# A change to a kernel

A Trainium2 kernel in raw Bass. Each change is traced through the code before it is run; then its result is given, and at the end why.

## The inputs

From the reference program:

~~~python
D_MODEL = 1024
BATCH = 1
SEQ = 128
DEPTH = 2
DEC_BATCH = 1
DEC_SEQ = 256
PAST_LEN = 128
GRID_W = 64
EPS = 1e-6
ATT_HEADS = 8
ATT_KV_HEADS = 2
HEAD_DIM = 64
ATT_GROUP = ATT_HEADS // ATT_KV_HEADS
ATT_W = ATT_HEADS * HEAD_DIM
KV_W = ATT_KV_HEADS * HEAD_DIM
ATT_COLS = ATT_W + 2 * KV_W
WINDOW = 128
BLK = 128
ROPE_BASE = 10000.0
RW_HEADS = 4
RW_HD = 64
RW_W = RW_HEADS * RW_HD
RW_W_RANK = 32
RW_A_RANK = 32
RW_G_RANK = 64
RW_COLS = 3 * RW_W + RW_W_RANK + RW_A_RANK + RW_G_RANK
RW_DECAY_SCALE = 0.606531
RW_GN_EPS = 64e-5
SSD_HEADS = 4
SSD_HD = 64
SSD_W = SSD_HEADS * SSD_HD
SSD_GROUPS = 2
SSD_STATE = 64
SSD_CONV_K = 3
SSD_CONV_DIM = SSD_W + 2 * SSD_GROUPS * SSD_STATE
SSD_CHUNK = 128
SSD_COLS = SSD_W + SSD_CONV_DIM + SSD_HEADS
IN_COLS = ATT_COLS + RW_COLS + SSD_COLS
MIX_W = ATT_W + RW_W + SSD_W
N_EXPERTS = 16
N_GROUPS = 4
EXP_PER_GROUP = N_EXPERTS // N_GROUPS
TOP_K = 2
D_FF = 256
MOE_BLK = 128
kernel_name = 'hybrid_diffusion_prefix_trunk_step'
~~~

The reference program's inputs, by name, type and shape:

~~~text
x_prompt: float32 [1, 128, 1024]
x_sample: float32 [1, 256, 1024]
cache_k: float32 [1, 2, 128, 2, 64]
cache_v: float32 [1, 2, 128, 2, 64]
state_rwkv: float32 [1, 2, 2, 4, 64, 64]
state_ssd: float32 [1, 2, 2, 4, 64, 64]
c: float32 [1, 1024]
c_ctx: float32 [1024]
w_mod: float32 [2, 1024, 6144]
b_mod: float32 [2, 6144]
norm1_w: float32 [2, 1024]
norm2_w: float32 [2, 1024]
w_in: float32 [2, 1024, 2436]
w_out: float32 [2, 1024, 1024]
q_norm_w: float32 [2, 64]
k_norm_w: float32 [2, 64]
attn_sink: float32 [2, 8]
rw_mu: float32 [2, 2, 896]
rw_w0: float32 [2, 2, 256]
rw_w_up: float32 [2, 2, 32, 256]
rw_a0: float32 [2, 2, 256]
rw_a_up: float32 [2, 2, 32, 256]
rw_g_up: float32 [2, 64, 256]
rw_k_k: float32 [2, 256]
rw_k_a: float32 [2, 256]
rw_r_k: float32 [2, 4, 64]
rw_ln_w: float32 [2, 256]
rw_ln_b: float32 [2, 256]
ssd_conv_w: float32 [2, 3, 512]
ssd_conv_b: float32 [2, 512]
ssd_dt_bias: float32 [2, 2, 4]
ssd_a_log: float32 [2, 2, 4]
ssd_d: float32 [2, 4]
ssd_norm_w: float32 [2, 256]
router_w: float32 [1024, 16]
router_bias: float32 [16]
exp_gate: float32 [2, 16, 1024, 256]
exp_up: float32 [2, 16, 1024, 256]
exp_down: float32 [2, 16, 256, 1024]
~~~

## The kernel

This version passes the check below. Parts that the changes do not touch are left out, as marked.

~~~python
import concourse.bass as bass
from concourse import mybir
from contextlib import ExitStack
DEPTH = 2
P = 128
D = 1024
KT = D // P
TILES = 3
COL = [0, P + 1, 2 * P + 1]
W = 3 * P + 1
LAT = COL[1]
TILE_COLUMNS = [(0, LAT), (LAT, COL[2]), (COL[2], W)]
SEGMENTS = [(0, 0, P), (1, LAT, W)]
# ... lines 14 to 17 left out
UQ, UK, UV, UR, URK, URV, ULORA, UZ, UX, UB, UC, UDT = 0, 4, 5, 6, 8, 10, 12, 13, 15, 17, 18, 19
# ... lines 19 to 21 left out
DT_ROWS = 64
# ... lines 23 to 40 left out
MOD_PLACES = ["start", "norm1", "sc0", "sc2", "pv1", "pv2", "rw", "rw2", "rw3", "ssd", "gate", "norm2", "rows", "held", "tail"]
MOD_AT = {(0, "start"): 1, (0, "norm1"): 3, (0, "sc0"): 1, (0, "sc2"): 1, (0, "pv1"): 1, (0, "pv2"): 1,
          (0, "rw"): 1, (0, "rw2"): 1, (0, "rw3"): 1, (0, "ssd"): 1, (0, "gate"): 1, (0, "norm2"): 1, (0, "tail"): 1,
          (1, "norm1"): 1, (1, "sc0"): 1, (1, "sc2"): 1, (1, "pv1"): 1, (1, "pv2"): 1, (1, "rw"): 1,
          (1, "rw3"): 1, (1, "ssd"): 1, (1, "gate"): 1}
# ... lines 46 to 59 left out
    for at in [(m, x) for m in range(DEPTH) for x in MOD_PLACES]:
# ... lines 61 to 73 left out
RW_BATCHES = [(0, 0), (0, 1), (1, 0), (2, 1), (2, 0), (1, 1)]
RW_STEPS = ["power1", "power2", "power3", "power4", "transpose", "cross0", "merge0", "cross1", "merge1"]
CHUNK = 64
CHUNKS = 2 * TILES
CONTEXT_STEPS = 2
def chunk_of(q, d):
    if q < CONTEXT_STEPS:
        return q if d == 0 else 1 - q
    return q if d == 0 else 7 - q
def batch_of(q, d):
    return RW_BATCHES.index((chunk_of(q, d) // 2, d))
def recurrence(q):
    out = [("values", q)]
    if q != 0:
        out.append(("carry", q))
    out += [("solve", q), ("state", q), ("output", q)]
    return out[:-2] + out[-1:] if q == CHUNKS - 1 else out
# ... lines 91 to 104 stand in the diff
    behind = {0: [], 2: [("factors", 0), ("factors", 1)] + recurrence(0) + recurrence(1),
              4: [("factors", 2), ("factors", 3)] + recurrence(2) + recurrence(3)}
    for first in (0, 2, 4):
        extra = behind[first]
        for n, step in enumerate(RW_STEPS):
            out += [(step, first)] + BESIDE.get((first, step), [])
# ... lines 111 to 117 stand in the diff
        if step[0] == "carry":
            out.append(("fill", "rw3"))
    return out
RW_ORDER = rw_order()
SSD_STATES = [(0, 0), (0, 1), (1, 0), (2, 1)]
# ... lines 123 to 126 left out
    at, out = 0, {}
# ... lines 128 to 136 left out
CONST_COLS, CONST_N = columns([
    ("ones", 128), ("ident", 128), ("bmod0", 48), ("bmod1", 48),
    ("n1_0", 8), ("n1_1", 8), ("n2_0", 8), ("n2_1", 8), ("eps", 1), ("eps_kk", 1), ("eps_gn", 1),
    ("ident64", 64), ("before", 128), ("router", 256), ("rbias", 16), ("rank16", 16), ("rank4", 4),
# ... lines 141 to 146 left out
OUT_COLUMNS = [(0, COL[2]), (COL[2], W)]
OUT_SEGMENTS = [[(0, 0, P), (1, LAT, COL[2])], [(1, COL[2], W)]]
# ... lines 149 to 159 left out
        for step in modulation_steps(l, place):
# ... lines 161 to 193 left out
        for step, t in ATT_STEPS:
# ... lines 195 to 206 left out
        for step, b in RW_ORDER:
# ... lines 208 to 321 left out
        for step, b in HELD_STEPS:
# ... lines 323 to 354 left out
def homes_of(stream, plan):
    order_of = {key: n for n, (key, _) in enumerate(plan)}
    last, number = [None] * len(HOMES), [0] * len(HOMES)
    home, before, count, early = [], [], [], set()
# ... lines 359 to 363 left out
        at = order_of[key[:3] + (0,) if key[0] == "out" else key]
# ... lines 365 to 396 left out
        last[i] = n
# ... lines 398 to 401 left out
        after = []
# ... lines 403 to 413 left out
    for l in range(DEPTH):
        first = [n for n in loads if stream[n][0][:2] == ("expert", l) and
                 (HOMES[home[n]][0] in ("sq", "hT", "ring") if before[n] is None else stream[before[n]][0][0] == "fixed")]
        at = sorted(loads.index(n) for n in first)
# ... lines 418 to 421 left out
        at = loads.index(next(n for n in loads if stream[n][0] == ("expert", l, STORED, 0)))
# ... lines 423 to 425 left out
def program(nc, a):
# ... lines 427 to 431 left out
    with ctx:
        def sb(name, n):
            return ctx.enter_context(nc.sbuf_tensor("sb_" + name, [P, n], fp32))
        def sem(name):
            return ctx.enter_context(nc.semaphore(name))
# ... lines 437 to 460 left out
        AREN = 14390
# ... lines 462 to 487 left out
        rw = [arena, 0, AREN]
# ... lines 489 to 493 left out
        S = [[carve(rw, 4, 64) for _ in range(2)] for _ in range(2)]
# ... lines 495 to 518 left out
        rw2 = [arena, reuse, AREN]
        tail = [u_flat, 0, 13 * (W + 2)]
        spare = [tmp, 0, 2 * W]
        g4 = [carve(rw2, 4, 4, 64) for _ in RW_BATCHES]
# ... lines 523 to 540 left out
        le = carve(ss, 8, W)
        ce = carve(ss, 8, 2 * P)
        decay_in = carve(ss, 4, 4)
        chunk_decay = carve(ss, 2, 4)
        assert ss[1] <= step_start
        ss = [arena, rw2[1], AREN]
        x_tm = carve(ss, TILES, 3 * P)
        h_mid = carve(ss, 4, 64)
        ss = [u_flat, UDT * (W + 2), U_TILES * (W + 2)]
        dtc = carve(ss, TILES, 2, DT_ROWS)
        ss = [arena, reuse, reuse + 2 * 1024]
        xdt = carve(ss, TILES, 2, 4, 64)
        ss = [arena, reuse + 2 * 1024, reuse + 6 * 1024]
        xdd = carve(ss, 4, 4, 64)
# ... lines 555 to 586 left out
        def C(name, rows=slice(0, P)):
            lo, hi = CONST_COLS[name]
            return consts[rows, lo:hi]
# ... lines 590 to 595 left out
        def bc(ap, dim, n):
            ap = ap.unsqueeze(dim)
            shape = list(ap.shape)
            shape[dim] = n
            return ap.broadcast_to(shape)
# ... lines 601 to 628 left out
        def read(*key):
            consumer = plan[index[key]][1]
            released[consumer] += 1
            assert read_no[key] == released[consumer], key
            return psum_read[consumer]
        def taken(eng, *key):
            eng.wait_ge(psum_read[plan[index[key]][1]], read_no[key])
# ... lines 636 to 642 left out
        def skip_reads(eng, consumer, l, b):
            first, end = block_groups(l, b)
            before = reads_before(consumer, first)
# ... lines 646 to 683 left out
        powers_ready = sem("powers_ready")
        matrices_ready = sem("matrices_ready")
        powers_plus_one = sem("powers_plus_one")
        cross_left_ready = sem("cross_left_ready")
# ... lines 688 to 690 left out
        silu_ready = sem("silu_ready")
        dt_parts = sem("dt_parts")
        cs_ready = sem("cs_ready")
        lat_decay_ready = sem("lat_decay_ready")
# ... lines 695 to 700 stand in the diff
        rw_mix_ready = sem("rw_mix_ready")
        zeros_set = sem("zeros_set")
        slots_cleared = sem("slots_cleared")
        assigned_ready = sem("assigned_ready")
# ... lines 705 to 721 left out
        def tokens_at(b):
            half = slice(0, SLOT) if b < EXPERTS else slice(SLOT, 2 * SLOT)
# ... lines 724 to 737 left out
        def _(sp):
# ... lines 739 to 797 left out
                        filled(sp, *stream[last][1])
                        sp.dma_start(consts[:, MIXER_CONSTS:MIXER_CONSTS + ITEM],
                                     a["consts"][:, MIXER_CONSTS:MIXER_CONSTS + ITEM]).then_inc(mixer_consts_loaded, 16)
                    load_item(stage_of(n), n, a["weights"][l * LAYER_ITEMS + where[2]])
            for t, (lo, hi) in enumerate(TILE_COLUMNS):
# ... lines 803 to 808 stand in the diff
            filled(pool, "u", 0, 3)
            pool.dma_start(x_slots.rearrange("(b p) c -> p b c", p=SLOT),
                           bc(o_flat[0:SLOT, 0:D], 1, BLOCKS)).then_inc(slots_cleared, 16)
            pool.dma_start(y_slots[STORED * SLOT:, :].rearrange("(b p) c -> p b c", p=SLOT),
                           bc(o_flat[0:SLOT, 0:D], 1, BLOCKS - STORED)).then_inc(slots_cleared, 16)
            for l in range(DEPTH):
# ... lines 815 to 824 stand in the diff
                pool.dma_start(shaped(a["new_ssd"][l], 4, 64), state_ssd[l]).then_inc(out_written, 16)
                pool.wait_ge(slots_cleared, 32)
                pool.wait_ge(rows_ready, l + 1)
                taken(pool, "hm", l, TILES - 1, 1)
                for k in range(2):
# ... lines 830 to 868 left out
                    for k, y in enumerate((y1, y2)):
                        c = k * TILES + t
                        pool.indirect_dma_start(y[:, t, :], None, y_slots,
                                                bass.IndirectOffsetOnAxis(rows[:, c:c + 1], 0))\
                            .then_inc(y_gathered[t], 16)
# ... lines 874 to 880 stand in the diff
            def next_item():
                n = items[0]
                where = stream[n][0]
                if where[0] == "expert" and where[2] >= EXPERTS:
                    ready = more_ready[where[1]][where[2] % 2 * EXPERT_ITEMS + where[3]]
# ... lines 886 to 965 left out
            def after_u(l, step):
                if step[:4] == "lora":
                    i = int(step[4])
                    parts = [("wl", (i // 2, i % 2), 0, 32), ("al", (i // 2, i % 2), 32, 64)]
# ... lines 970 to 1004 left out
                elif step == "dt_sums":
                    bank = open_bank(pe, "dts", l)
                    taken(pe, "u", l, U_PLACE[UDT])
                    mm(bank[0:DT_ROWS, 0:W], C("places"), u[:, UDT, 1:W + 1]).then_inc(psum_filled, 1)
                elif step == "rotation":
                    for i in range(5):
                        bank = open_bank(pe, "rope", l, i)
                        pe.wait_ge(qn_ready, 5 * l + i + 1)
                        mm(bank[:, 0:2 * P], C("rot"), qn[:, i, LAT:W]).then_inc(psum_filled, 1)
# ... lines 1014 to 1094 left out
            def ssd_step(l, step, k):
# ... lines 1096 to 1109 left out
                elif step == "ssd_tokens":
                    bank = open_bank(pe, "xt", l, k)
                    pe.wait_ge(silu_ready, l + 1)
# ... lines 1113 to 1115 left out
                elif step == "ssd_scores":
                    for g, p in enumerate(HALVES):
                        bank = open_bank(pe, "gt", l, k, g)
                        mm(bank[:, 0:P], u[p, UB, 1 + COL[k]:1 + COL[k] + P],
                           u[p, UC, 1 + COL[k]:1 + COL[k] + P]).then_inc(psum_filled, 1)
                elif step == "ssd_states":
                    bank = open_bank(pe, "hst", l)
                    pe.wait_ge(xdd_ready, l + 1)
# ... lines 1124 to 1129 left out
            def products(l, b):
# ... lines 1131 to 1153 left out
            def inverse_step(l, step, b):
# ... lines 1155 to 1163 left out
                elif step[:5] == "power":
                    k = int(step[-1])
                    if k == 1:
                        pe.wait_ge(powers_ready, len(RW_BATCHES) * l + b + 2)
# ... lines 1168 to 1176 left out
                    if k > 1:
                        banks_ = [open_bank(pe, "t", l, m, k) for m in pair]
                        if k == 2:
                            pe.wait_ge(matrices_ready, len(RW_BATCHES) * l + b + 2)
# ... lines 1181 to 1183 left out
                        else:
                            pe.wait_ge(powers_plus_one, len(RW_BATCHES) * l + b + k - 1)
# ... lines 1186 to 1197 left out
                elif step[:5] == "cross":
# ... lines 1199 to 1203 left out
                    else:
                        pe.wait_ge(cross_left_ready, len(RW_BATCHES) * l + b + 2)
# ... lines 1206 to 1223 left out
            def recurrence_step(l, step, q):
# ... lines 1225 to 1241 left out
                if step == "values":
                    bank = open_bank(pe, "rv", l, q)
                    for d in range(2):
                        taken(pe, "g4", l, batches[d], 1)
                    for j in range(4):
                        for d, side in enumerate(sides):
                            p = HALVES[j % 2]
                            last = mm(bank[side, 64 * j:64 * j + 64], g4[batches[d]][side, j, 0, :],
                                      rv_tm[side, j // 2, tiles[d], p])
                    last.then_inc(psum_filled, 1)
                elif step == "carry":
                    banks_ = [open_bank(pe, "rS", l, q, half) for half in range(2)]
                    if q == CONTEXT_STEPS:
# ... lines 1255 to 1257 left out
                    for i in range(2):
                        for d, side in enumerate(sides):
                            for half, p in enumerate(HALVES):
# ... lines 1261 to 1276 left out
                elif step == "state":
                    banks_ = [open_bank(pe, "st", l, q, d) for d in range(2)]
                    taken(pe, "kbt", l, batches[1])
                    for j in range(4):
                        for d, side in enumerate(sides):
                            i, p = j // 2, HALVES[j % 2]
# ... lines 1283 to 1285 left out
                    for j in range(4):
                        for d, side in enumerate(sides):
                            i, p = j // 2, HALVES[j % 2]
# ... lines 1289 to 1292 left out
                elif step == "output":
                    banks_ = [open_bank(pe, "y", l, q, d) for d in range(2)]
                    taken(pe, "x", l, q)
                    for k, left in ((1, None), (3, x_sol)):
                        for j in range(4):
                            for d, side in enumerate(sides):
                                i, p = j // 2, HALVES[j % 2]
                                lhsT = rv_tm[side, i, tiles[d], p] if left is None else left[side, j, :]
                                last = mm(banks_[d][p, i * 64:i * 64 + 64], lhsT, g4[batches[d]][side, j, k, :],
# ... lines 1302 to 1304 left out
                    if q:
                        bank = open_bank(pe, "yS", l, q)
                        for i in range(2):
                            for d in range(2):
                                for p in HALVES:
# ... lines 1310 to 1313 left out
            def mixer_ends(l):
# ... lines 1315 to 1323 left out
                    mm(bank[:, 0:W], C("head"), sq[:, i, :]).then_inc(psum_filled, 1)
                fill(l, "ssd")
                ssd_output(l, 2)
                fill(l, "gate")
            def ssd_output(l, t):
# ... lines 1329 to 1334 stand in the diff
                    for g in range(2):
                        for hh, p in enumerate(HALVES):
                            last = mm(banks_[g][p, 0:P], xdt[:, t, d, 2 * g + hh, :], le[:, 4 * d + 2 * g + hh, c0:c1],
                                      d == 0, d == 1 and t == 0)
                        if d == 1 and t == 0:
# ... lines 1340 to 1342 left out
                for d in range(2):
                    src = shaped(Lp("sssd"), 4, 64) if t == 1 + d else h_mid
                    for g, hh in ((0, 0), (1, 1), (0, 1), (1, 0)):
                        q = HALVES[g]
                        last = mm(banks_[g][HALVES[hh], 0:P], src[q, 2 * d + hh, :],
                                  ce[q, 4 * d + 2 * g + hh, (t - 1) * P:t * P], False, d == 1)
# ... lines 1349 to 1391 left out
            def moe(l):
                rw_ = shaped(C("router"), KT, 32)
                for half, tiles in enumerate(((0, 1), (2,))):
                    bank = open_bank(pe, "lg", l, half)
                    for k in range(KT):
                        pe.wait_ge(h_ready, KT * (3 * l + 1 + half) + k + 1)
                        for t in tiles:
                            last = mm(bank[32 * t:32 * t + 32, 0:P], rw_[:, k, :], hT[:, k, COL[t]:COL[t] + P],
# ... lines 1400 to 1404 left out
                for t in range(TILES):
                    for k in range(2):
                        bank = open_bank(pe, "hm", l, t, k)
                        for i in range(4):
                            last = tr(bank[:, i * P:(i + 1) * P], hT[:, 4 * k + i, COL[t]:COL[t] + P])
# ... lines 1410 to 1513 left out
                def more(b):
# ... lines 1515 to 1523 left out
                    with pe.Else():
                        first, end = block_groups(l, b)
                        pe.wait_ge(psum_filled, first)
                        for consumer in "av":
                            pe.wait_ge(psum_read[consumer], reads_before(consumer, first))
                        pe.nop().then_inc(psum_filled, end - first)
# ... lines 1530 to 1560 left out
        def _(act):
            chain = [0]
            def link(ins):
                chain[0] += 1
                ins.then_inc(chain_a, 1)
                act.wait_ge(chain_a, chain[0])
            def f(out, in_, func, **kw):
                return nc.scalar.activation(out, in_, func, **kw)
            def roots_next():
                nc.scalar.preload_act_table_set("natural_log_exp_and_others")
            def inverse_root(out, n, eps, *key, cols=(0, W)):
                bank = filled(act, *key)
                link(f(out, bank[:, cols[0]:cols[1]], ACT.Ln, bias=C(eps), scale=1.0 / n))
                f(out, out, ACT.Exp, scale=-0.5).then_inc(read(*key), 1)
# ... lines 1575 to 1580 left out
            def fill(l, place):
                for kind, ml, c in modulation_steps(l, place):
# ... lines 1583 to 1585 left out
                    f(mod_rows[c % 2][:, 0:P], bank[:, 0:P], ACT.Copy).then_inc(read("mod", ml, c), 1)
# ... lines 1587 to 1613 left out
            def shifts(before, first, segments):
                for k in range(KT):
                    act.wait_ge(h_scaled, before + k + 1)
                    for g, lo, hi in segments:
                        last = f(hT[:, k, lo:hi], hT[:, k, lo:hi], ACT.Identity,
                                 bias=mod[:, first + k, g:g + 1])
                    last.then_inc(h_ready, 1)
            def in_projection(l):
                for c in range(U_TILES):
# ... lines 1623 to 1626 left out
                    if c % 2:
                        bank = filled(act, "u", l, c)
                        tile = U_ORDER[c]
                        f(u[:, tile, 1:W + 1], bank[:, 0:W], ACT.Copy).then_inc(read("u", l, c), 1)
# ... lines 1631 to 1642 left out
            def after_u(l, step):
                if step[:4] == "lora":
# ... lines 1645 to 1649 left out
                    if i < 2:
                        bank = filled(act, "gg", l, i)
                        f(gate_rw[:, i, :], bank[:, 0:W], ACT.Copy).then_inc(read("gg", l, i), 1)
                    if i == 3:
                        roots_next()
                elif step == "key_squares":
                    both = shaped(tmp[:, :], 2, W)
                    logarithms(both, 1, "eps_kk", [("kkn", l, i) for i in range(2)])
                    f(both, both, ACT.Exp, scale=-0.5).then_inc(kk_root_ready, 1)
                elif step == "rw_values":
                    for i in range(2):
                        bank = filled(act, "rvt", l, i)
                        f(rv_tm[:, i, :, :], shaped(bank[:, 0:3 * P], 3, P), ACT.Copy).then_inc(read("rvt", l, i), 1)
                elif step == "qk_squares":
                    logarithms(qn, 64, "eps", [("qkms", l, i) for i in range(5)])
                    for i in range(5):
                        f(qn[:, i, :], qn[:, i, :], ACT.Exp, scale=-0.5).then_inc(qk_root_ready, 1)
                    act.wait_ge(decay_arg_ready, l + 1)
                    for d in range(2):
                        incl, s = (csum, DECAY) if d == 0 else (sgw, -DECAY)
                        last = f(kb[:, 0, d, :, :], incl[:, 2 * d:2 * d + 2, :], ACT.Exp, scale=s)
                    last.then_inc(kb_exp_ready, 1)
                elif step == "v_columns":
                    bank = filled(act, "vt", l)
                    f(v_tm, shaped(bank[:, 0:3 * P], 3, P), ACT.Copy).then_inc(read("vt", l), 1)
                elif step == "dt_sums":
                    bank = filled(act, "dts", l)
                    f(u[0:DT_ROWS, UDT, 1:W + 1], bank[0:DT_ROWS, 0:W], ACT.Copy).then_inc(read("dts", l), 1)
            def attention(l):
                def exps(t):
# ... lines 1680 to 1682 left out
                    for i in range(8):
                        g, m = heads_of(t, i)
                        h = 4 * g + m
                        if i % 4 == 0:
                            act.wait_ge(shifted_ready, 2 * (TILES * l + t) + i // 4 + 1)
                            f(att_cols[:, c + 32 + i:c + 36 + i], att_cols[:, c + 24 + i:c + 28 + i], ACT.Exp)
                        if t:
                            part = filled(act, "sc", l, t, i)[:, 0:n]
                        else:
                            part = filled(act, "sc", l, 0, g)[:, m * P:(m + 1) * P]
                        last = f(probs[t % 2][:, h, 0:n], part, ACT.Exp, bias=att_cols[:, c + 8 + i:c + 9 + i],
                                 scale=64 ** -0.5, accum_out=att_cols[:, c + 16 + i:c + 17 + i])
# ... lines 1695 to 1698 left out
                def copies(t):
                    for g in range(2):
                        for b in range(key_tiles(t)):
                            if plan[index["pT", l, t, g, b]][1] == "a":
                                bank = filled(act, "pT", l, t, g, b)
                                filled(act, "pv", l, t - 1)
                                f(probsT[:, b, 4 * g:4 * g + 4, :], shaped(bank[:, :], 4, P), ACT.Copy)\
                                    .then_inc(read("pT", l, t, g, b), 1)
                    bank = filled(act, "pv", l, t)
                    f(o[:, 0:4, COL[t]:COL[t] + P], shaped(bank[:, :], 4, P), ACT.Copy)\
                        .then_inc(read("pv", l, t), 1)
                def factors(d):
                    Dd, Fd = csum[:, 2 * d:2 * d + 2, :], sgw[:, 2 * d:2 * d + 2, :]
                    incl, excl, s = (Dd, Fd, -DECAY) if d == 0 else (Fd, Dd, DECAY)
                    f(ar[:, d, :, 0, :], excl, ACT.Exp, scale=s)
                    last = f(ar[:, d, :, 1, :], incl, ACT.Exp, scale=s)
                    if d:
                        last = f(decay_half, half_total, ACT.Exp, scale=DECAY)
                    last.then_inc(ar_exp_ready, 1)
                for step, t in ATT_STEPS:
                    if step == "scores":
                        exps(t)
                        if t == 1:
                            factors(0)
                        if t != 1:
                            fill(l, f"sc{t}")
                        if t == 2:
                            ssd_steps(l)
                            act.wait_ge(conv_ready, l + 1)
                            f(u[:, UX:UDT, 1:W + 1], conv, ACT.Silu).then_inc(silu_ready, 1)
                            f(u[:, UZ:UZ + 2, 1:W + 1], u[:, UZ:UZ + 2, 1:W + 1], ACT.Silu).then_inc(z_ready, 1)
                            roots_next()
                    else:
                        copies(t)
                        if t == 0:
                            factors(1)
                        if t:
                            fill(l, f"pv{t}")
            def ssd_steps(l):
                z = dt_t[0:DT_ROWS, :]
                raw = u[0:DT_ROWS, UDT, 1:W + 1]
                b1 = Lc("dtb", 0, slice(0, DT_ROWS))
                link(f(dta[0:DT_ROWS, :], raw, ACT.Abs, bias=b1))
                f(z, raw, ACT.Relu, bias=b1)
                f(neg_a[0:DT_ROWS, 0:1], Lc("alog", 0, slice(0, DT_ROWS)), ACT.Exp)
                link(f(dta[0:DT_ROWS, :], dta[0:DT_ROWS, :], ACT.Exp, scale=-1.0))
                f(dta[0:DT_ROWS, :], dta[0:DT_ROWS, :], ACT.Ln, bias=1.0).then_inc(dt_parts, 1)
            def rwkv_step(l, step, b):
# ... lines 1747 to 1749 left out
                s = b % 2
                def copy(out, *key):
                    bank = filled(act, *key)
                    n = out.shape[1] * out.shape[2]
# ... lines 1754 to 1761 stand in the diff
                        f(le[:, k, :], bank[:, 0:W], ACT.Copy).then_inc(read("cs", l, k), 1)
                elif step == "ssd_carry":
                    taken(act, "cs", l, 7)
                    f(ce, le[:, :, LAT:W], ACT.Exp).then_inc(lat_decay_ready, 1)
                elif step == "ssd_tokens":
# ... lines 1767 to 1775 stand in the diff
                        filled(act, "t", l, b, 3)
                        bank = filled(act, "p", l, b, 3)
                        f(power[0][:, 1, :, :], shaped(bank[:, 256:512], 4, 64), ACT.Copy)\
                            .then_inc(read("p", l, b, 3), 1)
                    elif k < 3:
                        if k == 1:
                            act.wait_ge(matrices_ready, len(RW_BATCHES) * l + b + 2)
                        for m in (1, 0):
                            if k == 2 and m == 0:
                                filled(act, "t", l, b, 2)
                            elif k == 2:
                                act.wait_ge(powers_plus_one, len(RW_BATCHES) * l + b + 1)
# ... lines 1788 to 1793 left out
                elif step == "merge0":
                    copy(inv[1], "t", l, b + 1, 5)
                    copy(invT[b + 1], "tt", l, b + 1, 0)
                elif step == "merge1":
                    copy(invT[b + 1], "tt", l, b + 1, 1)
                elif step == "factors":
# ... lines 1800 to 1806 left out
            def moe(l):
                for half, rows in enumerate((slice(0, 64), slice(64, 96))):
                    bank = filled(act, "lg", l, half)
                    f(logits[rows, :], bank[rows, 0:P], ACT.Copy).then_inc(read("lg", l, half), 1)
# ... lines 1811 to 1813 left out
                for t in range(TILES):
                    for k in range(2):
                        bank = filled(act, "hm", l, t, k)
                        f(h_tm[:, t, 512 * k:512 * k + 512], bank[:, :], ACT.Copy).then_inc(read("hm", l, t, k), 1)
# ... lines 1818 to 1824 left out
                def copy_tokens(b):
                    bank = filled(act, "xb", l, b)
                    f(turned_at(b), shaped(bank[:, :], KT, SLOT), ACT.Copy).then_inc(read("xb", l, b), 1)
                def gathered(pair):
                    for k in range(2):
                        bank = filled(act, "xp", l, pair, k)
                        f(xbT[:, 2 * pair:2 * pair + 2, 4 * k:4 * k + 4, :].rearrange("p b c s -> p c b s"),
                          shaped(bank[:, :], 4, 2, SLOT), ACT.Copy).then_inc(read("xp", l, pair, k), 1)
# ... lines 1833 to 1840 left out
                for b in range(STORED):
# ... lines 1842 to 1851 left out
                    if b == 5:
                        for t in range(TILES):
                            bank = filled(act, "oh", l, t)
                            f(share[:, t, :, :], shaped(bank[:, :], HELD, P), ACT.Copy).then_inc(read("oh", l, t), 1)
# ... lines 1856 to 1869 left out
                for step, b in HELD_STEPS:
# ... lines 1871 to 1876 left out
                    elif step == "hT" and b in TURNED_BY_ACT:
                        bank = filled(act, "hT", l, b)
                        f(hidT[b % 2], bank[:, 0:P], ACT.Copy).then_inc(read("hT", l, b), 1)
# ... lines 1880 to 1883 left out
            for l in range(DEPTH):
# ... lines 1885 to 1895 left out
                f(both, both, ACT.Exp, scale=-0.5).then_inc(gn_root_ready, 1)
# ... lines 1897 to 1902 left out
        def _(dve):
            v = nc.vector
            chain = [0]
            def link(ins):
                chain[0] += 1
                ins.then_inc(chain_v, 1)
                dve.wait_ge(chain_v, chain[0])
            def tt(out, x, y, op):
                return v.tensor_tensor(out, x, y, op)
            def stt(out, x, s, y, op0, op1):
                return v.scalar_tensor_tensor(out, x, s, y, op0, op1)
# ... lines 1914 to 1951 left out
            def rotation(l):
                for i in range(5):
                    bank = filled(dve, "rope", l, i)
                    link(tt(tmp[:, 0:2 * P], bank[:, 0:2 * P], C("sin"), ALU.mult))
                    tt(qn[:, i, LAT:W], qn[:, i, LAT:W], C("cos"), ALU.mult).then_inc(read("rope", l, i), 1)
# ... lines 1957 to 2027 left out
            def token_shift(l, *tiles):
# ... lines 2029 to 2033 left out
                for j in tiles:
                    last = stt(mixed_tiles[j], u[:, UR + j, 0:W], Lc("mu0", j), mixed_tiles[j], ALU.mult, ALU.add)
                link(last)
                for j in tiles:
                    last = stt(mixed_tiles[j], u[:, UR + j, 2:W + 2], Lc("mu1", j), mixed_tiles[j], ALU.mult, ALU.add)
# ... lines 2039 to 2045 left out
            def decay_sums(l):
# ... lines 2047 to 2050 left out
                for t in range(TILES):
                    ends = csum[:, :, COL[t]:COL[t] + P].rearrange("p k (c n) -> p k c n", n=CHUNK)[:, :, :, CHUNK - 1]
                    last = ts(half_total[:, :, 2 * t:2 * t + 2], ends, -0.5, None, ALU.mult)
                link(last)
                for t in range(TILES):
                    part = csum[:, :, COL[t]:COL[t] + P].rearrange("p k (c n) -> p k c n", n=CHUNK)
                    last = tt(part, part, bc(half_total[:, :, 2 * t:2 * t + 2], 3, CHUNK), ALU.add)
                link(last)
                tt(sgw, csum, sgw, ALU.subtract).then_inc(decay_arg_ready, 1)
            def bonus_inputs(l):
                link(token_shift(l, 0, 1))
                for i in range(2):
                    last = stt(sq[:, 2 + i, :], mixed_r[:, i, :], Lc("rk", i), mixed_k[:, i, :], ALU.mult, ALU.mult)
# ... lines 2064 to 2068 left out
            def key_factors(l):
                taken(dve, "al", l, 1, 1)
                for d in range(2):
                    last = stt(kb[:, 1, d, :, :], kdir, -1.0, asig[:, 2 * d:2 * d + 2, :], ALU.mult, ALU.mult)
# ... lines 2073 to 2092 left out
            def first_states(l):
                latent = shaped(Lp("srw"), 4, 64)
                for d in range(2):
                    k = slice(2 * d, 2 * d + 2)
                    c = chunk_of(CONTEXT_STEPS, d)
                    last = tt(S[1][0][:, k, :], latent[:, k, :], bc(decay_half[:, k, c], 2, 64), ALU.mult)
# ... lines 2099 to 2104 left out
            def rwkv_step(l, step, b):
                if step == "fill":
                    fill(l, b)
                elif step in RW_STEPS or step in ("products", "bases"):
                    inverse_step(l, step, b)
                elif step[:4] == "ssd_":
                    ssd_step(l, step, b)
# ... lines 2112 to 2142 stand in the diff
                            e = COL[t] + (P - 1 if d == 0 else 0)
                            last = v.tensor_copy(decay_in[:, i, :], le[:, 4 * d:4 * d + 4, e])
                        link(last)
                    for g in range(2):
                        bank = filled(dve, "gt", l, k, g)
                        for r in (2 * g, 4 + 2 * g):
# ... lines 2149 to 2162 stand in the diff
                            v.tensor_copy(state_ssd[l][:, 2 * d:2 * d + 2, :], src)
                        else:
                            for g, q in enumerate(HALVES):
                                for hh in range(2):
                                    last = stt(h_mid[q, 2 * d + hh, :], init[q, 2 * d + hh, :],
                                               chunk_decay[q, i - 2, 2 * g + hh:2 * g + hh + 1], src[q, hh, :],
                                               ALU.mult, ALU.add)
                    last.then_inc(read("hst", l), 1)
            def inverse_step(l, step, b):
                pair = (b, b + 1)
                one = bc(C("ident64"), 1, 4)
                def four(bank, at=0):
                    return shaped(bank[:, at:at + 256], 4, 64)
                if step == "products":
                    mask = bc(bc(C(f"rw{RW_BATCHES[b][1]}"), 1, 2), 1, 2)
                    for half in range(2):
                        bank = filled(dve, "g4", l, b, half)
                        tt(g4[b].rearrange("p j (a k) n -> p j a (k n)", k=2)[:, half::2, :, :],
                           shaped(bank[:, :], 2, 2, P), mask, ALU.mult)\
                            .then_inc(read("g4", l, b, half), 1)
                elif step == "bases":
# ... lines 2184 to 2186 left out
                    for s, m in enumerate(pair):
                        for half in range(2):
                            bank = filled(dve, "nd", l, m, half)
                            tt(power[s][:, 0, half::2, :], shaped(bank[:, 0:P], 2, 64),
                               bc(C(f"nd{RW_BATCHES[m][1]}"), 1, 2), ALU.mult).then_inc(read("nd", l, m, half), 1)
                    taken(dve, "g4", l, b + 1, 1)
                    for s, m in enumerate(pair):
                        tt(power[s][:, 1, :, :], g4[m][:, :, 2, :], bc(C("inv")[:, 0:64], 1, 4), ALU.mult)\
                            .then_inc(powers_ready, 1)
# ... lines 2196 to 2199 left out
                    for i, q in enumerate(HALVES):
                        last = tt(inv[1][HALVES[1 - i]], power[1][q, 0, :, :], bc(C("ident64", q), 1, 4), ALU.add)
                    last.then_inc(matrices_ready, 1)
                elif step[:5] == "power" and step != "power1":
# ... lines 2204 to 2209 left out
                    if k == 3:
                        bank = filled(dve, "p", l, b + 1, 3)
                        dve.wait_ge(powers_plus_one, len(RW_BATCHES) * l + b + 2)
                        tt(power[1][:, 1, :, :], four(bank, 256), one, ALU.add).then_inc(read("p", l, b + 1, 3), 1)
                    bank = filled(dve, "t", l, b, k)
                    if k == 2:
                        dve.wait_ge(matrices_ready, len(RW_BATCHES) * l + b + 1)
# ... lines 2217 to 2219 left out
                elif step[:5] == "cross":
                    k = int(step[-1])
                    mask = C("inv")[:, 64 * (1 + k):64 * (2 + k)]
                    for m in range(2):
                        bank = filled(dve, "cross", l, b + m, k)
                        tt(cross[m], four(bank), bc(mask, 1, 4), ALU.mult).then_inc(read("cross", l, b + m, k), 1)
                elif step == "merge0":
# ... lines 2227 to 2229 left out
                    v.tensor_copy(invT[b], four(bank)).then_inc(read("tt", l, b, 0), 1)
                elif step == "merge1":
                    bank = filled(dve, "tt", l, b, 1)
                    v.tensor_copy(invT[b], four(bank)).then_inc(read("tt", l, b, 1), 1)
            def recurrence_step(l, step, q):
                chain, final = int(q >= CONTEXT_STEPS), q == CONTEXT_STEPS - 1
# ... lines 2236 to 2242 left out
                elif step == "state":
                    if q:
                        if q > CONTEXT_STEPS or q == 1:
# ... lines 2246 to 2252 left out
                    for d in range(2):
                        bank = filled(dve, "st", l, q, d)
                        c = chunk_of(q, d)
                        for i in range(2):
# ... lines 2257 to 2259 left out
                            part = bank[:, i * 64:i * 64 + 64]
# ... lines 2261 to 2286 left out
            def rwkv_norm(l):
# ... lines 2288 to 2291 left out
                for i in range(2):
                    bank = filled(dve, "gnm", l, i)
                    stt(y_rw[:, i, :], bank[:, 0:W], -1.0 / 64, y_rw[:, i, :], ALU.mult, ALU.add).then_inc(read("gnm", l, i), 1)
# ... lines 2295 to 2360 left out
            def routing(l):
# ... lines 2362 to 2366 left out
                first, more = rt[:, 17, 16:32], rt[:, 17, 32:48]
# ... lines 2368 to 2407 left out
                tt(g3(19), shaped(bank[:, 0:48], TILES, 16), bc(first, 1, TILES), ALU.add).then_inc(read("pos", l), 1)
# ... lines 2409 to 2447 left out
            def moe(l):
# ... lines 2449 to 2461 left out
                def shares(t):
                    slots = bc(shaped(C("slot"), HELD, SLOT), 2, 2)
                    row, w = rt[:, 22, 6:12], w12
# ... lines 2465 to 2610 left out
def constants():
    import numpy as np
    i = np.arange(P)
    row, col = i[:, None], i[None, :]
    same = lambda n: (row // n == col // n).astype(np.float32)
# ... lines 2616 to 2661 left out
def kernel(**inputs):
# ... lines 2663 to 2753 left out
    rw = r["new_rw"].reshape(DEPTH, 2, 64, 2, 2, 64).transpose(0, 3, 4, 1, 5, 2).reshape(1, DEPTH, 2, 4, 64, 64)
# ... lines 2755 to 2757 left out
~~~

## The check

Each version is built for the chip and then run in the instruction-level simulator with its race detector on. The run must end, and the outputs must be finite and agree with the reference within bounds. A version can fail by a data race, a semaphore race, a deadlock, NaN or inf, wrong values, a read of memory that it has not written, or a refusal by the build. The simulator fills memory that was never written with NaN and refuses most reads of bytes that still belong to an earlier tile.

## Change 1, to the kernel above

~~~diff
--- before.py
+++ after.py
@@ -91,14 +91,14 @@
 BESIDE = {
     (0, "power1"): [("ssd_rows", 3), ("ssd_carry", 0)], (0, "power2"): [("products", 2)],
     (0, "power3"): [("products", 3)], (0, "power4"): [("ssd_tokens", 0)], (0, "transpose"): [("ssd_tokens", 1)],
-    (0, "cross0"): [("fill", "rw"), ("ssd_tokens", 2)], (0, "merge0"): [("ssd_args", 0)],
-    (0, "cross1"): [("bases", 2), ("ssd_args", 1)], (0, "merge1"): [("ssd_args", 2)],
-    (2, "power1"): [("products", 4), ("ssd_args", 3)], (2, "power2"): [("products", 5), ("ssd_decays", 0)],
-    (2, "power3"): [("ssd_args", 4)], (2, "power4"): [("ssd_args", 5)], (2, "transpose"): [("ssd_args", 6)],
-    (2, "cross0"): [("ssd_args", 7)], (2, "merge0"): [("ssd_decays", 1), ("ssd_queries", 0)],
-    (2, "cross1"): [("bases", 4), ("ssd_queries", 1)], (2, "merge1"): [("ssd_queries", 2)],
-    (4, "power1"): [("fill", "rw2"), ("ssd_queries", 3)], (4, "power2"): [("ssd_values", 0)],
-    (4, "power3"): [("ssd_values", 1)], (4, "power4"): [("ssd_values", 2)], (4, "transpose"): [("ssd_scores", 0)],
+    (0, "cross0"): [("fill", "rw"), ("ssd_tokens", 2)], (0, "merge0"): [],
+    (0, "cross1"): [("bases", 2), ], (0, "merge1"): [],
+    (2, "power1"): [("products", 4), ], (2, "power2"): [("products", 5), ("ssd_decays", 0)],
+    (2, "power3"): [], (2, "power4"): [], (2, "transpose"): [],
+    (2, "cross0"): [], (2, "merge0"): [("ssd_decays", 1), ],
+    (2, "cross1"): [("bases", 4), ], (2, "merge1"): [],
+    (4, "power1"): [("fill", "rw2"), ], (4, "power2"): [],
+    (4, "power3"): [], (4, "power4"): [], (4, "transpose"): [("ssd_scores", 0)],
     (4, "cross0"): [("ssd_scores", 1)], (4, "merge0"): [("ssd_scores", 2)]}
 def rw_order():
     out = [("products", 0), ("products", 1), ("bases", 0), ("ssd_columns", 0)] + [("ssd_rows", k) for k in range(3)]
@@ -111,7 +111,7 @@
             k = -(-len(extra) // (len(RW_STEPS) - n))
             out += extra[:k]
             extra = extra[k:]
-    out += [("ssd_ends", 0), ("factors", 4), ("factors", 5)] + recurrence(4)
+    out += [("factors", 4), ("factors", 5)] + recurrence(4)
     out += [("ssd_states", 0)]
     for step in recurrence(5):
         out.append(step)
@@ -695,6 +695,9 @@
         le_arg_ready = sem("le_arg_ready")
         le_ready = sem("le_ready")
         xdd_ready = sem("xdd_ready")
+        ends_kept = sem("chunk_decays_kept")
+        queries_ready = sem("queries_ready")
+        values_ready = sem("values_ready")
         gated_sq_ready = sem("gated_sq_ready")
         z_ready = sem("z_ready")
         mix_ready = sem("mix_ready")
@@ -803,6 +806,7 @@
                 taken(sp, "yt", DEPTH - 1, t, 1)
                 sp.dma_start(shaped(a["y"][:, :], KT, W)[:, :, lo:hi], xT[:, :, lo:hi]).then_inc(y_out_written, 16)
             sp.wait_ge(y_out_written, 16 * TILES)
+        HALVES = (slice(0, 64), slice(64, P))
         @block.gpsimd
         def _(pool):
             pool.wait_ge(zeros_set, 1)
@@ -815,10 +819,52 @@
                 pool.wait_ge(kv_copied, 2 * (l + 1))
                 pool.dma_start(a["new_k"][l], new_k[l][:, :]).then_inc(out_written, 16)
                 pool.dma_start(a["new_v"][l], new_v[l][:, :]).then_inc(out_written, 16)
-                for b in range(len(RW_BATCHES)):
-                    pool.wait_ge(powers_ready, len(RW_BATCHES) * l + b - b % 2 + 2)
-                    left = g4[b][:, :, 2, :]
-                    pool.tensor_tensor(left, left, bc(C("ident64"), 1, 4), ALU.add).then_inc(cross_left_ready, 1)
+                def cross_parts(first):
+                    for b in (first, first + 1):
+                        pool.wait_ge(powers_ready, len(RW_BATCHES) * l + b - b % 2 + 2)
+                        left = g4[b][:, :, 2, :]
+                        pool.tensor_tensor(left, left, bc(C("ident64"), 1, 4), ALU.add).then_inc(cross_left_ready, 1)
+                def decay_masks(d):
+                    for t in range(TILES):
+                        part = le[:, 4 * d:4 * d + 4, COL[t]:COL[t] + P]
+                        last = pool.tensor_tensor(part, part, bc(C(f"ssd{d}"), 1, 4), ALU.add)
+                    last.then_inc(le_arg_ready, 1)
+                def queries():
+                    for i, (t, d) in enumerate(SSD_STATES[2:]):
+                        e = (t - 1) * P + (P - 1 if d == 0 else 0)
+                        last = pool.tensor_copy(chunk_decay[:, i, :], ce[:, 4 * d:4 * d + 4, e])
+                    last.then_inc(ends_kept, 1)
+                    pool.wait_ge(ends_kept, l + 1)
+                    for g, q in enumerate(HALVES):
+                        for d in range(2):
+                            r = 4 * d + 2 * g
+                            pool.tensor_tensor(ce[q, r:r + 2, :], ce[q, r:r + 2, :], bc(u[q, UC, 1 + LAT:1 + W], 1, 2),
+                                               ALU.mult).then_inc(queries_ready, 1)
+                def weighted_values():
+                    for t in range(TILES):
+                        taken(pool, "xt", l, t)
+                        xv = x_tm[:, t, 0:2 * P].rearrange("p (h c) -> p h c", h=4)
+                        for d in range(2):
+                            last = pool.tensor_tensor(xdt[:, t, d, :, :], xv, bc(dtc[:, t, 0, 32 * d:32 * d + 4], 2, 64),
+                                                      ALU.mult)
+                        last.then_inc(values_ready, 1)
+                cross_parts(0)
+                pool.wait_ge(lat_decay_ready, l + 1)
+                decay_masks(0)
+                cross_parts(2)
+                decay_masks(1)
+                pool.wait_ge(silu_ready, l + 1)
+                queries()
+                pool.wait_ge(queries_ready, 4 * (l + 1))
+                cross_parts(4)
+                taken(pool, "y", l, CONTEXT_STEPS - 1, 1)
+                weighted_values()
+                taken(pool, "gt", l, 0, 0)
+                taken(pool, "y", l, 3, 1)
+                pool.wait_ge(values_ready, TILES * (l + 1))
+                for i, (t, d) in enumerate(SSD_STATES):
+                    last = pool.tensor_tensor(xdd[:, i, :, :], xdt[:, t, d, :, :], bc(decay_in[:, i, :], 2, 64), ALU.mult)
+                last.then_inc(xdd_ready, 1)
                 taken(pool, "st", l, CONTEXT_STEPS - 1, 1)
                 pool.dma_start(shaped(a["new_rw"][l], 4, 64), state_rw[l]).then_inc(out_written, 16)
                 taken(pool, "hst", l)
@@ -874,7 +920,6 @@
                 for b in (EXPERTS + 2, EXPERTS + 3):
                     pool.wait_ge(more_xb_loaded[l][b - EXPERTS], 16)
             pool.wait_ge(out_written, 16 * 4 * DEPTH)
-        HALVES = (slice(0, 64), slice(64, P))
         @block.tensor
         def _(pe):
             items = [0]
@@ -1329,6 +1374,7 @@
                 c0, c1 = COL[t], COL[t] + P
                 banks_ = [open_bank(pe, "ys", l, t, g) for g in range(2)]
                 taken(pe, "gt", l, t, 1)
+                pe.wait_ge(values_ready, TILES * l + t + 1)
                 if t:
                     taken(pe, "hst", l)
                 for d in range(2):
@@ -1754,8 +1800,9 @@
                     f(out, shaped(bank[:, 0:n], out.shape[1], out.shape[2]), ACT.Copy).then_inc(read(*key), 1)
                 if step == "ssd_columns":
                     bank = filled(act, "dtt", l)
-                    f(dtc, bank[:, 0:6 * DT_ROWS].rearrange("p (t k r) -> p t k r", t=TILES, k=2), ACT.Copy)\
-                        .then_inc(read("dtt", l), 1)
+                    parts = bank[:, 0:6 * DT_ROWS].rearrange("p (t k r) -> p t k r", t=TILES, k=2)
+                    f(dtc[:, :, 0, :], parts[:, :, 0, :], ACT.Copy)
+                    f(dtc[:, :, 1, :], parts[:, :, 1, :], ACT.Copy, scale=-1.0).then_inc(read("dtt", l), 1)
                 elif step == "ssd_rows":
                     for k in (b, 4 + b):
                         bank = filled(act, "cs", l, k)
@@ -1767,9 +1814,13 @@
                     bank = filled(act, "xt", l, b)
                     f(x_tm[:, b, :], bank[:, 0:3 * P], ACT.Copy).then_inc(read("xt", l, b), 1)
                 elif step == "ssd_decays":
-                    act.wait_ge(le_arg_ready, 8 * l + 4 * (b + 1))
-                    part = le[:, 4 * b:4 * b + 4, :]
-                    f(part, part, ACT.Exp).then_inc(le_ready, 1)
+                    act.wait_ge(le_arg_ready, 2 * l + b + 1)
+                    taken(act, "dtt", l)
+                    for k in range(4):
+                        for t in range(TILES):
+                            part, row = le[:, 4 * b + k, COL[t]:COL[t] + P], 32 * b + k
+                            last = f(part, part, ACT.Exp, bias=dtc[:, t, 1, row:row + 1])
+                    last.then_inc(le_ready, 1)
                 elif step[:5] == "power":
                     k = int(step[-1])
                     if k == 3:
@@ -2112,31 +2163,7 @@
                 else:
                     recurrence_step(l, step, b)
             def ssd_step(l, step, k):
-                if step == "ssd_args":
-                    d, row = k // 4, 32 * (k // 4) + k % 4
-                    dve.wait_ge(lat_decay_ready, l + 1)
-                    taken(dve, "dtt", l)
-                    for t in range(TILES):
-                        part = le[:, k, COL[t]:COL[t] + P]
-                        last = stt(part, part, dtc[:, t, 1, row:row + 1], C(f"ssd{d}"), ALU.subtract, ALU.add)
-                    last.then_inc(le_arg_ready, 1)
-                elif step == "ssd_queries":
-                    if k == 0:
-                        dve.wait_ge(lat_decay_ready, l + 1)
-                        dve.wait_ge(silu_ready, l + 1)
-                        for i, (t, d) in enumerate(SSD_STATES[2:]):
-                            e = (t - 1) * P + (P - 1 if d == 0 else 0)
-                            last = v.tensor_copy(chunk_decay[:, i, :], ce[:, 4 * d:4 * d + 4, e])
-                        link(last)
-                    g, d = divmod(k, 2)
-                    q, r = HALVES[g], 4 * d + 2 * g
-                    tt(ce[q, r:r + 2, :], ce[q, r:r + 2, :], bc(u[q, UC, 1 + LAT:1 + W], 1, 2), ALU.mult)
-                elif step == "ssd_values":
-                    taken(dve, "xt", l, k)
-                    xv = x_tm[:, k, 0:2 * P].rearrange("p (h c) -> p h c", h=4)
-                    for d in range(2):
-                        tt(xdt[:, k, d, :, :], xv, bc(dtc[:, k, 0, 32 * d:32 * d + 4], 2, 64), ALU.mult)
-                elif step == "ssd_scores":
+                if step == "ssd_scores":
                     if k == 0:
                         dve.wait_ge(le_ready, 2 * (l + 1))
                         for i, (t, d) in enumerate(SSD_STATES):
@@ -2149,14 +2176,10 @@
                             x = le[:, r:r + 2, COL[k]:COL[k] + P]
                             last = tt(x, x, bc(bank[:, 0:P], 1, 2), ALU.mult)
                         last.then_inc(read("gt", l, k, g), 1)
-                elif step == "ssd_ends":
-                    taken(dve, "gt", l, TILES - 1, 1)
-                    for i, (t, d) in enumerate(SSD_STATES):
-                        last = tt(xdd[:, i, :, :], xdt[:, t, d, :, :], bc(decay_in[:, i, :], 2, 64), ALU.mult)
-                    last.then_inc(xdd_ready, 1)
                 elif step == "ssd_states":
                     init = shaped(Lp("sssd"), 4, 64)
                     bank = filled(dve, "hst", l)
+                    dve.wait_ge(queries_ready, 4 * (l + 1))
                     for i, (t, d) in enumerate(SSD_STATES):
                         src = shaped(bank[:, i * P:(i + 1) * P], 2, 64)
                         if t == 0:
~~~

### Trace

1. Hunks in order.
- BESIDE/rw_order: drops `ssd_args`, `ssd_queries`, `ssd_values`, `ssd_ends`.
- Semaphores: adds `ends_kept`, `queries_ready`, `values_ready`.
- `HALVES` moves above the gpsimd block.
- Pool: the cross_left loop becomes `cross_parts`; adds `decay_masks` (le), `queries` (chunk_decay, ce), `weighted_values` (xdt) and xdd.
- PE `ssd_output`: adds a wait on `values_ready`.
- ACT `ssd_columns`: dtc is written in two halves, the second negated.
- ACT `ssd_decays`: 12 Exps with bias per call.
- DVE: four steps are removed and a `queries_ready` wait is added in `ssd_states`.

2. Dropped steps. The printed ones touch no PSUM, so the read order asserted in `read` is not disturbed by their bodies. The plan lines at 195-206 are left out. `ssd_decays`, `ssd_scores` and `ssd_states` keep their places. `HALVES` is defined before its first use in `queries`.

3. dtc. The second ACT op carries `read("dtt")`. ScalarE is strict FIFO, so its completion covers the first half. Readers of half 1: the new Exp bias, behind `taken(act, "dtt", l)`. Printed code shows only the removed `ssd_args` as another reader, so the sign flip has one user. Readers of half 0: pool, after `taken(pool, "xt", l, t)`. xt is copied by ACT in `ssd_tokens`, later than `ssd_columns` and on the same read semaphore, so its number is above dtt's.

4. Mask arithmetic. Before: (le - c) + mask, then Exp. After: (le + mask), then Exp(x + bias) with bias = -c. ACTIVATE computes func(scale·in + bias), so unmasked entries, with mask 0, give le - c. `Lc`-style [P,1] biases are used elsewhere, and `dtc[:, t, 1, row:row+1]` is [128,1] fp32. Row check: b=1, k=3 gives 35; the old k=7 gave 32+3=35. Columns: COL = 0, 129, 257, so 0-127, 129-256, 257-384. Column 128 no longer gets Exp. Is it read? decay_in uses COL[t] or COL[t]+127, the scores use COL[k]..+128, and PE uses c0:c1. The ce Exp reads LAT=129 and up. Column 128 has no printed reader.

5. le ordering. `ssd_rows` writes it (ACT), then `ssd_carry` reads it and increments lat_decay_ready to l+1. Pool waits on that before masking, so both the write and the ce read are done. `le_arg_ready` gets 1 per d: layer 0 gives 1, 2; layer 1 gives 3, 4. ACT waits 2l+b+1 = 1, 2, 3, 4. Only the last of the three pool ops increments. The Trainium skill's GPSIMD page says each core goes through its own partitions and starts N+1 after its share of N; an instruction completes when all eight cores are done. So the last op's completion covers the first two. `le_ready` reaches 2(l+1) after two calls, and DVE waits for it before touching le.

6. Mask constants on pool. Are they loaded? Pool first waits on `powers_ready`, which DVE increments after reading C("nd…") and C("inv"). The load waits themselves are left out, so nothing more is claimed.

7. queries. Each copy takes [128,4] from ce into chunk_decay; `ends_kept` = l+1 is waited before ce is overwritten, so the WAR is closed. ce[q, r:r+2] is [64,2,256]; u[q, UC, 130:386] is 256 columns, broadcast to 2. For (g,d), r = 0,4,2,6: all eight rows are covered for their halves, as k=0..3 did. silu_ready covers UC. Four increments per layer; DVE waits 4(l+1), then reads chunk_decay and increments hst's read. PE reads ce only at t≥1, behind `taken(pe, "hst", l)`, so the chain pool → DVE → PE holds. Layer 1's chunk_decay write: layer 0's pool passed `taken(pool, "hst", l)`, after the DVE reads.

8. xdt bytes. `rw2` and xdt both begin at `reuse`; g4 takes 4·4·64 = 1024 floats per batch. xdt is 3·2·4·64 = 1536 floats, inside g4[0] and g4[1]. xdd begins at reuse+2048 and takes 1024, exactly g4[2]. Could pool overwrite live g4? batch_of: q=0,1 use batches 0,1; q=2,3 use chunks (2,5) and (3,4), so batches 2 and 3; q=4,5 use 4 and 5. Pool waits for y(l,1,1) before xdt: the final printed readers of g4[0..1], PE's `output` of q=1, must have filled that bank, and `state` and `values` of q=1 come earlier on PE. The skill says MATMULs complete in program order. The yS operands (1310-1313) are left out; whether they name g4 is not shown. xdd waits for y(l,3,1), which releases g4[2] the same way.

9. xdt readers. PE `ssd_output` waits 3l+t+1: values 1,2,3 then 4,5,6; pool increments once per t in order. Pool's own xdd read waits 3(l+1). xv is [128,4,64] and the dtc slice [128,4] broadcasts to [128,4,64]: shapes match. All operands are SBUF, so the ban on GPSIMD touching PSUM is respected. Partitions never cross cores, and RAW pairs on pool also have waits.

10. decay_in. DVE copies it, `link`s, and increments gt(l,0,0) later; pool waits on that. `last.then_inc(xdd_ready)` gives l+1, waited by PE in `ssd_states`. The old wait for gt(l,2,1) vanished from xdd, but xdd reads neither gt nor le. PE's `ssd_output` has its own gt wait.

11. Deadlock? Pool sequence against others:
- cross_parts(0): powers_ready from bases 0.
- lat_decay: ACT at (0,power1).
- cross_parts(2): DVE bases 2 at (0,cross1).
- masks(1): needed by ACT at (2,merge0); depends only on the above.
- silu: ACT in attention, earlier.
- cross_parts(4): bases 4 at (2,cross1). PE needs it at (4,cross0).
- y(1,1): recurrence 1, in behind[2], finished by (2,merge1).
- gt(0,0): (4,transpose), needing le_ready.
- y(3,1): in behind[4], before `ssd_states`.
Could PE at first=2 cross0 wait on something pool cannot reach? It needs cross_left 6l+4, which follows only mask(0). No cycle.

12. Removed DVE waits: lat_decay_ready, dtt, silu_ready, xt, gt(2,1), one link. Later DVE reads of u or le come after le_ready, incremented by ACT after silu, carry and dtt. A left-out DVE line that leaned on the removed link cannot be checked. Layer 1 rewrites of dtc and x_tm follow pool's reads through values_ready and xdd_ready to PE.

13. Weighing. No printed line breaks. The riskiest new access is pool's xdt write over g4[0] and g4[1], closed by `taken(pool, "y", l, CONTEXT_STEPS - 1, 1)`. What remains is the unseen yS operands and incidental ordering on DVE. The forecast is a pass.

Verdict before the run: it passes the check (chance of passing: 82 in 100).

### Result

The version passed the check.

## Why change 1 passed

A near version failed with a data race:

~~~text
RaceCondition: Serialization hazard (Pool instruction with Q7 core 0 reading SBUF partitions 64-79 then Pool instruction with Q7 core 4 reading SBUF partitions 64-79): the earlier instruction is Pool instruction #25 and engine Pool is only synchronized with Pool instructions through #21 when the current instruction issues; two Q7 cores both reading, or both writing, the same 16 SBUF partitions at the same time can corrupt data and hang the Pool engine (seen on trn2 hardware). Make the Pool engine wait for the earlier instruction's completion before it issues the current one.
Earlier instruction:
[cut]
~~~

From that version to this one:

~~~diff
--- before.py
+++ after.py
@@ -842,5 +842,4 @@
                                                ALU.mult).then_inc(queries_ready, 1)
                 def weighted_values():
-                    pool.wait_ge(queries_ready, 4 * (l + 1))
                     for t in range(TILES):
                         taken(pool, "xt", l, t)
@@ -857,4 +856,5 @@
                 pool.wait_ge(silu_ready, l + 1)
                 queries()
+                pool.wait_ge(queries_ready, 4 * (l + 1))
                 cross_parts(4)
                 taken(pool, "y", l, CONTEXT_STEPS - 1, 1)
~~~

The easiest place to break is a Pool instruction whose operand starts at partition 64 standing next to one that starts at 0. In `queries()` the second pass of `for g, q in enumerate(HALVES)` uses `slice(64, P)`. Q7 cores are counted from the operand's start partition, so core 0 serves partitions 64-79 there. In the full-height `left` add of `cross_parts(4)`, core 4 serves them.

The rule comes from the message: two cores must not both read, or both write, the same 16 partitions at once. The GPSIMD page adds that consecutive Pool instructions are no barrier between cores.

Here `pool.wait_ge(queries_ready, 4 * (l + 1))` stands between `queries()` and `cross_parts(4)`. Four multiplies per layer make 4, then 8, so all have completed. The near version put that wait inside `weighted_values()`, after `cross_parts(4)`, whose own `powers_ready` wait does not cover the four multiplies. Its message fits: likely #21 is the last `tensor_copy`, covered by the `ends_kept` wait, and #22 to #25 are the four multiplies, #25 being the last.

That `ends_kept` wait also separates the full-height copies from the start-64 multiplies; a version without it is not run. The old kernel had no start-64 multiply on Pool: `ssd_queries` ran on DVE.

On a chip. No chip run of this version is shown, and a pass in the simulator leaves that open.

The trace in hindsight. The forecast was right, but the trace did not close the main risk. Step 9 states "Partitions never cross cores": in `queries()` the `g = 1` multiplies start at 64, so core 0 serves 64-79, which core 4 serves in every full-height Pool instruction.

Step 7 credits `ends_kept` with the WAR on `ce` only. Step 11 lists the Pool order without the `queries_ready` wait before `cross_parts(4)`, the line that mattered.

The byte overlaps and batch numbers in step 8 recount correctly. The pass settles, for the simulator, the doubts left open over the yS operands and the removed DVE `link`. Steps 6, 8 and 12 rested partly on left-out lines, as they said; step 7's claim that PE reads `ce` only at t≥1 leans on a left-out guard.

To carry over. When elementwise work moves to Pool, write down each operand's start partition, and between neighbours that start differently but share partitions, look for a Pool wait on the earlier one's completion, even where they share no bytes.
